# A change to a kernel

A Trainium2 kernel in Tile for eight cores. Each change is traced through the code before it is run; then its result is given, and at the end why.

## The inputs

From the reference program:

~~~python
D_MODEL = 1024
BATCH = 1
SEQ = 1024
DEPTH = 2
N_MIXERS = 4
DN_ALPHA = (2.0 * DEPTH) ** 0.25
DN_BETA = (8.0 * DEPTH) ** -0.25
LN_EPS = 1e-5
GDN_HEADS = 8
GDN_DK = D_MODEL // GDN_HEADS
GDN_DV = D_MODEL // GDN_HEADS
GDN_CONV = 4
GDN_CHUNK = 64
RET_HEADS = 4
RET_DK = D_MODEL // RET_HEADS
RET_DV = 2 * D_MODEL // RET_HEADS
RET_CHUNK = 128
RET_ROPE_BASE = 10000.0
GMLP_CHUNK = 128
GMLP_WIDTH = 2 * D_MODEL
GMLP_GROUPS = 8
SB_HEADS = 16
SB_DH = D_MODEL // SB_HEADS
SB_BLOCK = 128
FFN_HIDDEN = ((8 * D_MODEL // 3 + 255) // 256) * 256
FFN_CONV = 3
kernel_name = 'hybrid_interleaved_gdn_ret_gmlp_sb_trunk'
F32 = jnp.float32
~~~

The reference program's inputs, by name, type and shape, before any split over the cores:

~~~text
x: bfloat16 [1, 1024, 1024]
c: bfloat16 [1, 1024]
cond_w: bfloat16 [1024, 1024]
cond_b: bfloat16 [1024]
ada_w: bfloat16 [2, 1024, 6144]
ada_b: bfloat16 [2, 6144]
ln_g: bfloat16 [2, 2, 1024]
ln_b: bfloat16 [2, 2, 1024]
ffn_up: bfloat16 [2, 1024, 5632]
ffn_conv_w: bfloat16 [2, 3, 2816]
ffn_conv_b: bfloat16 [2, 2816]
ffn_down: bfloat16 [2, 2816, 1024]
gdn_w_in: bfloat16 [1024, 4112]
gdn_conv_w: bfloat16 [4, 3072]
gdn_a_log: bfloat16 [8]
gdn_dt_bias: bfloat16 [8]
gdn_norm_w: bfloat16 [128]
gdn_w_out: bfloat16 [1024, 1024]
ret_w_in: bfloat16 [1024, 6144]
ret_w_out: bfloat16 [2048, 1024]
gmlp_w_in: bfloat16 [1024, 4096]
gmlp_ln_g: bfloat16 [2048]
gmlp_ln_b: bfloat16 [2048]
gmlp_w_s: bfloat16 [8, 128, 128]
gmlp_b_s: bfloat16 [8, 128]
gmlp_w_out: bfloat16 [2048, 1024]
sb_w_in: bfloat16 [1024, 3072]
sb_w_out: bfloat16 [1024, 1024]
~~~

## The kernel

This version passes the check below. Parts that the changes do not touch are left out, as marked.

~~~python
import math
from contextlib import ExitStack
import ml_dtypes
import numpy as np
import concourse.bass as bass
from concourse import mybir
BF = mybir.dt.bfloat16
F32 = mybir.dt.float32
AF = mybir.ActivationFunctionType
OP = mybir.AluOpType
AX = mybir.AxisListType
GROUPS = [list(range(8))]
# ... lines 13 to 32 left out
def _lvmasks():
# ... lines 34 to 36 left out
    for lv in range(1, 7):
        s = 1 << lv
        out.append(-1.0 * (((i // s) % 2 == 1) & (i // (2 * s) == c // s)))
    return np.stack(out, 1)
def _rope():
# ... lines 42 to 46 left out
    for h in range(4):
# ... lines 48 to 50 left out
        tabs.append(np.stack([c * up, s * up, c * dn, s * dn], 1))
    return np.stack(tabs, 0)
def kernel(tc, ins, outs):
    nc = tc.nc
    V, S, P = nc.vector, nc.scalar, nc.gpsimd
# ... lines 56 to 62 left out
    def after(dma, trig):
        tc.add_manual_dep(
            dma.ins,
            trig.ins.name,
# ... lines 67 to 77 left out
    def act_set(name):
        f = S.preload_act_table_set(name)
# ... lines 80 to 82 left out
    def ACT(*a, **k):
        r = S.activation(*a, **k)
        if tab_state["fence"] is not None:
            nosync(r, tab_state["fence"])
        tab_state["used"].append(r)
# ... lines 88 to 110 left out
    with ExitStack() as st:
# ... lines 112 to 149 left out
        P.memset(half[:], -0.5)
        P.memset(phalf[:], 0.5)
        P.memset(vf[:], 0.0)
# ... lines 153 to 157 left out
        wu = pool.tile([128, 8, 2, 352], BF, name="wu", tag="wu", bufs=1)
        pend = []
        def later(out_ap, in_ap):
            pend.append((out_ap, in_ap))
        def feed(trig, n):
            for o, i in pend[:n]:
                after(nc.sync.dma_start(out=o, in_=i), trig)
            del pend[:n]
# ... lines 166 to 170 left out
        def load_wu(l):
            t = wu if l == 0 else pool.tile([128, 8, 2, 352], BF, name="wu", tag="wu", bufs=1)
# ... lines 173 to 177 left out
        def load_wd(l, t):
            dn = ins["ffn_down"][l].rearrange("(r c) n -> c r n", r=8)
            return load_w16(dn[t * 128:t * 128 + (128 if t < 2 else 96)], f"wd{l}{t}")
# ... lines 181 to 186 left out
        def outproj(pairs, py=None, part=(0, 1)):
            if py is None:
                py = ps("py", tag="L")
            a0, a1 = (len(pairs) * part[0]) , (len(pairs) * part[1])
            for i in range(int(round(a0)), int(round(a1))):
                a, w = pairs[i]
                for c in range(8):
                    T.matmul(py[:, c * 64:(c + 1) * 64], lhsT=w[:, c * 128:(c + 1) * 128], rhs=a, start=(i == 0 and c == 0), stop=(i == len(pairs) - 1 and c == 7))
            return py
        def ln_a(py, h, gi):
            py = py[:].rearrange("p (c t) -> p c t", c=8)
            tsq = pool.tile([128, 8, 2, 64], BF, name="tsq", tag="tsq", bufs=2)
            yg = pool.tile([128, 8, 64], F32, name="yg", tag="yg", bufs=1)
            for c4 in range(2):
                cs = slice(c4 * 4, c4 * 4 + 4)
                V.tensor_mul(yg[:, cs], py[:, cs], gcolT[:, gi, cs].unsqueeze(2).to_broadcast([128, 4, 64]))
                V.scalar_tensor_tensor(tsq[:, cs, 0, :], xaT[h][:, cs], ALPHA, yg[:, cs], OP.mult, OP.add)
                S.activation(tsq[:, cs, 1, :], tsq[:, cs, 0, :], AF.Square)
            return tsq
        def ln_b(tsq):
            pst = ps("pst", tag="st")
            for c in range(8):
                T.matmul(pst[:, 0:128], lhsT=meanw[:], rhs=tsq[:, c], start=(c == 0), stop=(c == 7))
            return pst
        def ln_rstd(pst):
            var = pool.tile([128, 64], F32, name="var", tag="var", bufs=2)
            rst = pool.tile([128, 64], F32, name="rst", tag="rst", bufs=2)
            S.activation(var[:], pst[:, 0:64], AF.Square)
            V.tensor_sub(var[:], pst[:, 64:128], var[:])
            ACT(rst[:], var[:], AF.Ln, bias=epst[:, 0:1])
            ACT(rst[:], rst[:], AF.Exp, scale=-0.5)
            return pst[:, 0:64], rst
        def ln_c(tsq, pst, h, gi, stage):
# ... lines 220 to 222 left out
            with tc.collective(replica_groups=GROUPS, shared_outs=[hflat[h][:]], sems=4) as cc:
                mean, rst = ln_rstd(pst)
# ... lines 225 to 228 left out
                for q in range(4):
# ... lines 230 to 234 left out
                    S.activation(mine[:, k, :], xn[:, k, :], AF.Identity, scale=affA[:, stage, k:k + 1], bias=affB[:, stage, k:k + 1])
                    incs.append(cc.remote_dma_broadcast_einops(
                        hT[h][:, :, ks, :].rearrange("p r k t -> p r (k t)"), mine[:, ks, :].rearrange("p k t -> p (k t)"), remote_sem=cc.sems[q], repeat="R p f -> S p R f"))
# ... lines 238 to 243 left out
        def ffn_mm(wu, h, t, ks=range(8), pgu=None):
            w = 128 if t < 2 else 96
            if pgu is None:
                pgu = [ps("pf") for g in range(2)]
            for k in ks:
                for g in range(2):
                    T.matmul(pgu[g][0:w, :], lhsT=wu[:, k, g, t * 128:t * 128 + w], rhs=rhs_(h, k), start=(k == 0), stop=(k == 7))
            return pgu
        def ffn_act(l, fp, pgu, h, t, tails):
# ... lines 253 to 259 left out
            S.copy(gr[0:w, 2:514], pgu[0][0:w, :])
# ... lines 261 to 272 left out
            V.tensor_mul(cc_[0:w, :], pgu[1][0:w, :], cc_[0:w, :])
# ... lines 274 to 282 left out
        def ffn_send(cc, i, rcs, act, h, t):
            w = 128 if t < 2 else 96
            incs = cc.remote_dma_broadcast_einops(rcs[h, t][0:w], act[0:w], remote_sem=cc.sems[i], rearrange="R p S f -> S p R f")
            cc.wait_inc(cc.sems[i], incs, acquire=[rcs[h, t][0:w]])
            return cc.last_trigger
        def ffn_pairs(h, rcs, wd):
            return [(rcs[h, t][0:w, r, :], wd[t][0:w, r, :]) for t, w in ((0, 128), (1, 128), (2, 96)) for r in range(8)]
        fp = st.enter_context(tc.sbuf_pool(name="ffn", bufs=1, reuse_waits="tile"))
        with tc.sbuf_pool(name="gdn", bufs=1) as gp:
# ... lines 292 to 300 left out
            cw = gp.tile([128, 8, 128], BF, name="cw", tag="sq")
# ... lines 302 to 352 left out
            trig0 = gather(rec[:, :, 0:16], part[:, 0:16], "R p f -> S p R f")
# ... lines 354 to 376 left out
            wgo = load_w16(ins["gdn_w_out"].rearrange("(k p) n -> p k n", p=128), "wgo")
            load_wu(0)
            feed(trig0, 8)
# ... lines 380 to 387 left out
            def x_ev(hf, kp, px):
                for k2 in range(2):
# ... lines 390 to 392 left out
                    else:
                        S.activation(hG[hf][:, k, :], px[:, k2 * 512:k2 * 512 + 512], AF.Identity, scale=affA[:, 0, k:k + 1], bias=mod[:, k:k + 1])
# ... lines 395 to 410 left out
            def u_proj(g, hf, eng):
                box = {}
                def unit(k):
                    if k == 0:
                        if hf == 0:
                            raws[g] = gp.tile([128, 1028], BF, name=f"raw{g}")
                            P.memset(raws[g][:, 0:3], 0.0)
                            qkv[g] = gp.tile([128, 1024], BF, name=f"qkv{g}")
                        box["p"] = ps("pr")
                    T.matmul(box["p"][:], lhsT=wg[:, g, k, :], rhs=hG[hf][:, k, :], start=(k == 0), stop=(k == 7))
                    if k == 7:
                        eng(raws[g][:, 3 + hf * 512:515 + hf * 512], box["p"][:])
                return [lambda k=k: unit(k) for k in range(8)]
            diag = gp.tile([128, 12, 128], BF, name="diag")
            def u_conv(g, hf, log=False):
                box = {}
                def unit(j):
                    if j == 0:
                        box["p"] = ps("pc")
                    pc = box["p"]
                    T.matmul(pc[:], lhsT=diag[:, g * 4 + j, :], rhs=raws[g][:, hf * 512 + j:hf * 512 + j + 512], start=(j == 0), stop=(j == 3))
                    if j == 3:
                        th = gp.tile([128, 512], F32, name="th", tag="th", bufs=2)
                        o = qkv[g][:, hf * 512:hf * 512 + 512]
                        if log:
                            ACT(th[:], pc[:], AF.Exp, scale=-2.0)
                            V.tensor_scalar(th[:], th[:], 1e30, 1.0, OP.min, OP.add)
                            ACT(th[:], th[:], AF.Ln)
                            ACT(th[:], th[:], AF.Exp, scale=-1.0)
                            V.scalar_tensor_tensor(o, th[:], 2.0, pc[:], OP.mult, OP.mult)
                        else:
                            ACT(th[:], pc[:], AF.Tanh)
                            V.scalar_tensor_tensor(o, th[:], 1.0, pc[:], OP.add, OP.mult)
                return [lambda j=j: unit(j) for j in range(4)]
            def run(us):
                for u in us:
                    u()
            queue = []
            def F(n):
                for _ in range(min(n, len(queue))):
# ... lines 451 to 458 stand in the diff
                        for k in range(8):
                            T.matmul(pz[:, n2 * 130:n2 * 130 + 130], lhsT=tok_(n, k), rhs=wz[:, k, :], start=(k == 0), stop=(k == 7))
                    n0 = 4 * hf + 2 * h2
                    pz3 = pz[:, 0:260].rearrange("p (n c) -> p n c", n=2)
                    V.tensor_copy(ab[:, n0:n0 + 2, :], pz3[:, :, 128:130])
                    S.copy(zs[:, n0:n0 + 2, :], pz3[:, :, 0:128])
            def zsilu(hf):
                z4 = zs[:, 4 * hf:4 * hf + 4, :]
                th = gp.tile([128, 512], F32, name="th", tag="th", bufs=2)
                ACT(th[:].rearrange("p (n d) -> p n d", n=4), z4, AF.Tanh, scale=0.5)
                V.scalar_tensor_tensor(z4, th[:].rearrange("p (n d) -> p n d", n=4), 1.0, z4, OP.add, OP.mult)
                P.tensor_mul(z4, z4, nwh[:].unsqueeze(1).to_broadcast([128, 4, 128]))
            def bc4(a, hf):
                return a[:, 4 * hf:4 * hf + 4].unsqueeze(2).to_broadcast([128, 4, 128])
            av, nv, eb1, sp, g_ = small("av"), small("nv"), small("eb1"), small("sp"), small("g_")
            ngc, gls, egl, ekd, egc, nk = small("ngc"), small("gls"), small("egl"), small("ekd"), small("egc"), small("nk")
            sn, den = small("sn"), small("den")
            ssq, rms, ssqq = small("ssq"), small("rms"), small("ssqq")
            ghl = gp.tile([128, 2, 8], BF, name="ghl")
            rgs = {}
            def decay_a(hf):
                h = slice(4 * hf, 4 * hf + 4)
                V.tensor_scalar_add(av[:, h], ab[:, h, 0], dtb[:])
                S.activation(nv[:, h], av[:, h], AF.Abs)
                ACT(nv[:, h], nv[:, h], AF.Exp, scale=-1.0)
                ACT(nv[:, h], nv[:, h], AF.Ln, bias=1.0)
                ACT(eb1[:, h], ab[:, h, 1], AF.Exp, scale=-1.0)
# ... lines 486 to 493 left out
            def decay_b(hf):
                h = slice(4 * hf, 4 * hf + 4)
                pgc = ps("pgc", tag="L")
                for i in range(2):
                    T.matmul(pgc[:, 0:4], lhsT=msk[:, 0, :], rhs=ghl[:, i, h], start=(i == 0), stop=(i == 1))
                for i in range(2):
                    T.matmul(pgc[:, 8:12], lhsT=onesb, rhs=ghl[:, i, h], start=(i == 0), stop=(i == 1))
                V.tensor_scalar_mul(ngc[:, h], pgc[:, 0:4], -1.0)
                V.tensor_copy(gls[:, h], pgc[:, 8:12])
                p2 = ps("pgb2")
                for i in range(2):
                    T.matmul(p2[:], lhsT=onesb, rhs=rgs[hf][i][:], start=(i == 0), stop=False)
                T.matmul(p2[:], lhsT=ident, rhs=msk[:, 3, :].unsqueeze(1).to_broadcast([128, 4, 128]), start=False, stop=True)
                for n in range(hf * 4, hf * 4 + 4):
                    ACT(emi[:, n, :], p2[:, (n % 4) * 128:(n % 4) * 128 + 128], AF.Exp, bias=ngc[:, n:n + 1])
            egbs = {}
            def decay_c(hf):
                h = slice(4 * hf, 4 * hf + 4)
                p1 = ps("pgb")
                for i in range(2):
                    T.matmul(p1[:], lhsT=onesb, rhs=rgs[hf][i][:], start=(i == 0), stop=(i == 1))
                ACT(egc[:, h], ngc[:, h], AF.Exp, scale=-1.0)
                ACT(egl[:, h], gls[:, h], AF.Exp)
                V.tensor_add(ekd[:, h], gls[:, h], ngc[:, h])
                ACT(ekd[:, h], ekd[:, h], AF.Exp)
                egbs[hf] = gp.tile([128, 512], BF, name="egb", tag="egb", bufs=2)
                ACT(egbs[hf][:], p1[:], AF.Exp)
                V.tensor_scalar_mul(egc[:, h], egc[:, h], -1.0)
# ... lines 522 to 524 left out
            def gram(hf):
# ... lines 526 to 539 left out
                P.tensor_tensor(nk[:, h], den[:, h], phalf[:, 0:4], OP.pow)
                for n in range(4 * hf, 4 * hf + 4):
                    V.scalar_tensor_tensor(AT[:, n, :], pa[:, (n % 4) * 128:(n % 4) * 128 + 128], sn[:, n:n + 1], emi[:, n, :], OP.mult, OP.mult)
            def inv_a(hf):
                am = gp.tile([128, 4, 128], BF, name="am", tag="am", bufs=1)
                V.tensor_mul(am[:], AT[:, hf * 4:hf * 4 + 4, :], msk[:, 2, :].unsqueeze(1).to_broadcast([128, 4, 128]))
                tt = gp.tile([128, 512], BF, name=f"TT{hf}")
                V.tensor_sub(tt[:].rearrange("p (n d) -> p n d", n=4), ib, am[:])
                TT[hf] = tt
                return am
            def inv_b(hf, am):
                tm = gp.tile([128, 512], BF, name=f"Tm{hf}")
                pt0 = ps("pt0", BF, 1024)
                for n in range(4):
                    T.transpose(pt0[:, n * 128:(n + 1) * 128], am[:, n, :], ident)
                V.tensor_sub(tm[:].rearrange("p (n d) -> p n d", n=4), ib, pt0[:, 0:512].rearrange("p (n d) -> p n d", n=4))
                Tm[hf] = tm
# ... lines 557 to 559 left out
            def inv_u(hf, lv):
                s = 1 << lv
                U = gp.tile([128, 512], BF, name="U", tag="U", bufs=3)
                V.memset(U[:], 0.0)
                pu = ps("pu")
                for n in range(4):
                    T.matmul(pu[:, n * 64:(n + 1) * 64], lhsT=AT[:, hf * 4 + n, :], rhs=sel(Tm[hf][:], 0, s, n), start=True, stop=True)
                V.tensor_mul(
                    U[:].rearrange("p (n m two s) -> p n m two s", n=4, two=2, s=s)[:, :, :, 0, :],
                    pu[:, 0:256].rearrange("p (n m s) -> p n m s", n=4, s=s),
                    lvm[:, lv - 1, :].rearrange("p (m s) -> p m s", s=s).unsqueeze(1).to_broadcast([128, 4, 64 // s, s]),
                )
                return U
            def inv_t(hf, lv, U):
                s = 1 << lv
                if lv < 6:
                    pt1 = ps("pt1")
                    for n in range(4):
                        T.matmul(pt1[:, n * 64:(n + 1) * 64], lhsT=TT[hf][:, n * 128:(n + 1) * 128], rhs=sel(U[:], 0, s, n), start=True, stop=True)
                    tsel = sel(Tm[hf][:], 0, s)
                    V.tensor_add(tsel, tsel, pt1[:, 0:256].rearrange("p (m s) -> p m s", s=s))
                pt2 = ps("pt2")
                for n in range(4):
                    T.matmul(pt2[:, n * 64:(n + 1) * 64], lhsT=U[:, n * 128:(n + 1) * 128], rhs=sel(TT[hf][:], 1, s, n), start=True, stop=False)
                    T.matmul(pt2[:, n * 64:(n + 1) * 64], lhsT=ident, rhs=sel(TT[hf][:], 1, s, n), start=False, stop=True)
                S.copy(sel(TT[hf][:], 1, s), pt2[:, 0:256].rearrange("p (m s) -> p m s", s=s))
            kp_ = gp.tile([128, 8, 128], BF, name="kp")
            xaT = [pool.tile([128, 8, 64], BF, name="xaT", tag=f"xaT{h}", bufs=2) for h in range(2)]
            nwh = gp.tile([128, 128], BF, name="nwh")
            def f_k(hf):
                h = slice(4 * hf, 4 * hf + 4)
                pk = ps("pk", BF, 1024)
                for n in range(4):
                    T.transpose(pk[:, n * 128:(n + 1) * 128], qkv[1][:, (4 * hf + n) * 128:(4 * hf + n + 1) * 128], ident)
                kt = gp.tile([128, 4, 128], BF, name="kt", tag="kt", bufs=1)
                S.copy(kt[:], pk[:, 0:512].rearrange("p (n d) -> p n d", n=4))
                P.tensor_mul(kxbv[:, h, 0:128], kt[:], bc4(egc, hf))
                P.tensor_mul(kp_[:, h], kt[:], bc4(ekd, hf))
            def f_v(hf):
                h = slice(4 * hf, 4 * hf + 4)
                pk = ps("pvt", BF, 1024)
                for n in range(4):
                    T.transpose(pk[:, n * 128:(n + 1) * 128], qkv[2][:, (4 * hf + n) * 128:(4 * hf + n + 1) * 128], ident)
                V.tensor_mul(kxbv[:, h, 128:256], pk[:, 0:512].rearrange("p (n d) -> p n d", n=4), bc4(nk, hf))
            def f_q1(hf):
                h = slice(4 * hf, 4 * hf + 4)
# ... lines 606 to 612 stand in the diff
                    T.matmul(pb[:, (n % 4) * 128:(n % 4) * 128 + 128], lhsT=kT[:, n * 128:(n + 1) * 128], rhs=qT[:, n * 128:(n + 1) * 128], start=True, stop=True)
                V.tensor_mul(PT[:, h, :], pb[:].rearrange("p (n d) -> p n d", n=4), emi[:, h, :])
                return sq
            def f_q2(hf, sq):
                h = slice(4 * hf, 4 * hf + 4)
                pq = ps("pq")
                for n in range(4):
                    T.matmul(pq[:, n:n + 1], lhsT=sq[:, n * 128:(n + 1) * 128], rhs=onesb[:, 0:1], start=True, stop=True)
                V.tensor_scalar(ssqq[:, h], pq[:, 0:4], 1e-6, 1.28e-4, OP.add, OP.mult)
            def f_x():
                pk = ps("pxr", BF, 1024)
                for k in range(8):
                    T.transpose(pk[:, k * 128:(k + 1) * 128], xres[:, k * 128:(k + 1) * 128], ident)
                for h in range(2):
                    S.copy(xaT[h][:], pk[:].rearrange("p (n h d) -> p n h d", n=8, h=2)[:, :, h, :])
            def f_vec():
                pv3 = ps("pv3", BF)
                T.transpose(pv3[:, 0:64], vb[:], ident[0:64, 0:64])
                for t in range(3):
                    w = 128 if t < 2 else 96
                    T.transpose(pv3[0:w, 128 + t * 16:144 + t * 16], vf[:, t * 128:t * 128 + w], ident[0:16, 0:16])
                V.tensor_copy(vcol[:], pv3[:, 0:64])
                V.tensor_copy(fcol[:, 0:2], pv3[:, 128:160].rearrange("p (t c) -> p t c", t=2))
                V.tensor_copy(fcol[0:96, 2], pv3[0:96, 160:176])
            hold = {}
            mvs = {}
            def mv(q):
                pm2 = ps("pm2")
                matvecs(q, pm2, 0)
                V.tensor_copy(part[:, 16 * q:16 * q + 16], pm2[:, 0:16])
            def mv_send():
                mvs["trig"] = gather(rec[:, :, 16:96], part[:, 16:96], "R p f -> S p R f")
            def ops_a(hf):
                for h2 in (2 * hf, 2 * hf + 1):
                    pw = ps("pw")
                    for n in (2 * h2, 2 * h2 + 1):
                        T.matmul(pw[:, (n % 2) * 256:(n % 2) * 256 + 256], lhsT=TT[n // 4][:, (n % 4) * 128:(n % 4) * 128 + 128], rhs=kxbv[:, n, :], start=True, stop=True)
                    for n in (2 * h2, 2 * h2 + 1):
                        pws = pw[:, (n % 2) * 256:(n % 2) * 256 + 256]
                        if n % 2 == 0:
                            V.tensor_scalar_mul(wv[:, n, :], pws, sn[:, n:n + 1])
                        else:
                            S.mul(wv[:, n, :], pws, sn[:, n:n + 1])
            def ops_x(hf):
# ... lines 657 to 659 left out
                S.copy(XT[:, hf * 4:hf * 4 + 4, :], px2[:].rearrange("p (n d) -> p n d", n=4))
# ... lines 661 to 666 left out
            ga = [gp.tile([128, 8, 64], BF, name=f"ga{h}") for h in range(2)]
            oss = gp.tile([128, 4, 128], BF, name="oss", bufs=1)
            Sbs = []
            def chain(n, Sf):
# ... lines 671 to 675 left out
                Sf2 = gp.tile([128, 128], F32, name="Sf", tag="Sf", bufs=2)
# ... lines 677 to 679 left out
                else:
                    V.scalar_tensor_tensor(Sb[:], Sf[:], egl[:, n:n + 1], pc_, OP.mult, OP.add)
                    V.scalar_tensor_tensor(Sf2[:], Sf[:], egl[:, n:n + 1], pc_, OP.mult, OP.add)
                Sbs.append(Sb)
                return Sf2
            def post_a(h):
# ... lines 686 to 693 left out
                S.activation(sqo[:], po[:], AF.Square)
                V.tensor_reduce(ssq[:, b:b + 4], sqo[:].rearrange("p (n d) -> p n d", n=4), AX.X, OP.add)
                V.scalar_tensor_tensor(rms[:, b:b + 4], ssq[:, b:b + 4], 1.0 / 128, ssqq[:, b:b + 4], OP.mult, OP.add)
                if h == 0:
                    P.tensor_tensor(rms[:, b:b + 4], rms[:, b:b + 4], half[:, 0:4], OP.pow)
                else:
                    ACT(rms[:, b:b + 4], rms[:, b:b + 4], AF.Ln)
                    ACT(rms[:, b:b + 4], rms[:, b:b + 4], AF.Exp, scale=-0.5)
                for m in range(b, b + 4):
                    cm = slice((m % 4) * 128, (m % 4) * 128 + 128)
                    V.scalar_tensor_tensor(oss[:, m % 4, :], po[:, cm], rms[:, m:m + 1], zs[:, m, :], OP.mult, OP.mult)
            def post_b(h):
                pg2 = ps("pg2", BF, 1024)
                for m in range(4):
                    T.transpose(pg2[:, m * 128:m * 128 + 128], oss[:, m, :], ident)
                S.copy(go[h][:].rearrange("p s t -> p (s t)"), pg2[:, 0:512])
                return a2a(ga[h][:], go[h][:], "R p S f -> S p R f")
            def mods():
                V.tensor_reduce(mod[:, 16:96], rec[:, :, 16:96].rearrange("p r f -> p f r"), AX.X, OP.add)
                V.tensor_add(mod[:, 16:96], mod[:, 16:96], vac[:, 16:96])
                for i in range(4):
                    c0 = (16, 40, 64, 88)[i]
                    V.tensor_scalar_add(gcolT[:, i, :], mod[:, c0:c0 + 8], 1.0)
                for stg, (lnrow, shc) in {1: (0, 24), 2: (1, 48), 3: (2, 72)}.items():
                    gcol = vcol[:, lnrow * 8:lnrow * 8 + 8]
                    bcol = vcol[:, 32 + lnrow * 8:32 + lnrow * 8 + 8]
                    sc = gp.tile([128, 8], F32, name="sc1p", tag="sc1p", bufs=2)
                    V.tensor_scalar_add(sc[:], mod[:, shc + 8:shc + 16], 1.0)
                    V.tensor_mul(affA[:, stg, :], gcol, sc[:])
                    V.tensor_mul(affB[:, stg, :], bcol, sc[:])
# ... lines 724 to 730 stand in the diff
            V.tensor_copy(dcol[:], pv2[:, 0:12])
            for m in (4, 5, 6, 7, 8, 9, 10, 11, 0, 1, 2, 3):
                P.tensor_scalar(diag[:, m, :], ident, dcol[:, m:m + 1], 0.5, OP.mult, OP.mult)
            run(u_proj(1, 0, S.copy))
            pxs = [x_tr(1, kp) for kp in range(2)]
            run(u_conv(1, 0, log=True))
            decay_b(0)
            for kp in range(2):
                x_ev(1, kp, pxs[kp])
            pxs = [x_tr(1, kp) for kp in range(2, 4)]
            scr = wbig.tile([128, 8192], BF, name="scr", tag="w")
            kxbv = scr[:, 0:2048].rearrange("p (n d) -> p n d", n=8)
            PT = scr[:, 7168:8192].rearrange("p (n d) -> p n d", n=8)
            qg = scr[:, 6144:7168]
# ... lines 745 to 763 stand in the diff
                inv_t(0, lv, U)
# ... lines 765 to 827 stand in the diff
            wr = ins["ret_w_in"].rearrange("(k p) n -> p k n", p=128)
            wqk = rw.tile([128, 8, 2, 256], BF, name="wqk")
            wvg = rw.tile([128, 8, 2, 256], BF, name="wvg")
            tab = rw.tile([128, 4, 1024], BF, name="tab")
            if True:
                for g in range(2):
                    later(wqk[:, :, g, :], wr[:, :, bass.ds(hp * 256 + g * 1024, 256)])
                for g in range(2):
                    later(wvg[:, :, g, :], wr[:, :, bass.ds(pid * 256 + 2048 + g * 2048, 256)])
                for g in range(2):
                    later(tab[:, 2 * g:2 * g + 2, :], roped[bass.ds(hp, 1)].rearrange("o p f t -> p (o f) t")[:, 2 * g:2 * g + 2, :])
                wro = [load_w16(ins["ret_w_out"].rearrange("(k p) n -> p k n", p=128)[:, 0:8], "wro0")]
                pgu = ffn_mm(wu, 0, 2)
                acts[0, 2] = ffn_act(0, fp, pgu, 0, 2, tails)
                hts = [(0, 0), (0, 1), (0, 2), (1, 0), (1, 1), (1, 2)]
                with ffn_coll(rcs, hts) as cc:
                    for i, (h, t) in enumerate(hts):
                        if h == 1:
                            pgu = ffn_mm(wu, h, t)
                            acts[h, t] = ffn_act(0, fp, pgu, h, t, tails)
                        feed(ffn_send(cc, i, rcs, acts[h, t], h, t), (2, 2, 2, 2, 2, 0)[i])
                py0 = outproj(ffn_pairs(0, rcs, wd))
                tsq0 = ln_a(py0, 0, 1)
                py1 = outproj(ffn_pairs(1, rcs, wd), None, (0, 2 / 3))
                pst = ln_b(tsq0)
                outproj(ffn_pairs(1, rcs, wd), py1, (2 / 3, 1))
                trig = ln_c(tsq0, pst, 0, 1, 2)
                tsq1 = ln_a(py1, 1, 1)
            with tc.sbuf_pool(name="ret", bufs=1, reuse_waits="tile") as rp_:
# ... lines 857 to 860 left out
                def new_mo(h):
                    mo[h] = [rp_.tile([128, 8, 2, 64], BF, name=f"mo{h}{g}", tag=f"mo{g}", bufs=1) for g in range(2)]
                mr = [[rp_.tile([128, 8, 2, 64], BF, name=f"mr{h}{g}") for g in range(2)] for h in range(2)]
                def ret_qk(h, g):
# ... lines 865 to 870 left out
                    for d in range(2):
                        ev_ = S.copy(raws[d][:], pr2[d][:])
                    feed(ev_, 2)
# ... lines 874 to 880 left out
                def ret_vp(h, d):
# ... lines 882 to 885 left out
                    feed(S.copy(vT[:], pv_[:]), 1)
# ... lines 887 to 892 left out
                def ret_g(h, d):
                    pg_ = ps("pg_")
                    for k in range(8):
                        T.matmul(pg_[:], lhsT=wvg[:, k, 1, d * 128:d * 128 + 128], rhs=rhs_(h, k), start=(k == 0), stop=(k == 7))
                    return pg_
                def ret_ga(h, d, pg_):
                    e_ = rp_.tile([128, 512], F32, name="ge", tag="ge", bufs=2)
                    ACT(e_[:], pg_[:], AF.Exp, scale=-1.0)
                    V.tensor_scalar(e_[:], e_[:], 1e30, 1.0, OP.min, OP.add)
                    ACT(e_[:], e_[:], AF.Ln)
                    ACT(e_[:], e_[:], AF.Exp, scale=-1.0)
                    V.tensor_mul(mo[h][1][:, :, d, :], e_[:].rearrange("p (s t) -> p s t", s=8), pg_[:].rearrange("p (s t) -> p s t", s=8))
                def ret_coll(h, g, n):
                    src = mo[h][g][:].rearrange("p s d t -> p s (d t)")
                    feed(a2a(mr[h][g][:].rearrange("p s d t -> p s (d t)"), src, "R p S f -> S p R f"), n)
                def ret_scores(h):
                    sts = []
                    for j in range(4 * h + 4):
# ... lines 911 to 913 left out
                        pst = ps("psc")
                        for d in range(2):
                            T.matmul(pst[:, 0:w], lhsT=kr[d][:, j * 128:(j + 1) * 128], rhs=qr[d][:, i0:i0 + w], start=(d == 0), stop=(d == 1))
                        if j >= 4 * h:
                            V.tensor_mul(stl[:, 0:128], pst[:, 0:128], msk[:, 0, :])
                            if w > 128:
                                S.copy(stl[:, 128:w], pst[:, 128:w])
                        else:
                            (S.copy if j % 2 else V.tensor_copy)(stl[:], pst[:])
                        sts.append((stl, w))
                    return sts
                def ret_o(h, sts):
                    for d in range(2):
# ... lines 927 to 929 left out
                        (V.tensor_copy if d else S.copy)(mo[h][0][:, :, d, :], po[:].rearrange("p (s t) -> p s t", s=8))
                def std_sq(h):
                    ro = mr[h][0][:].rearrange("p s d t -> p (s d) t")
                    sq = rp_.tile([128, 16, 64], BF, name="rsq", tag="rsq", bufs=1)
                    for u in range(2):
                        S.activation(sq[:, 8 * u:8 * u + 8], ro[:, 8 * u:8 * u + 8], AF.Square)
                    return sq
                def std_stat(h, sq):
                    ro = mr[h][0][:].rearrange("p s d t -> p (s d) t")
                    pst = ps("pstr", tag="st")
                    p4 = pst[:].rearrange("p (a h t) -> p a h t", a=2, h=4)
                    for a, src in ((0, ro), (1, sq)):
                        for hd in range(4):
                            for c in range(4):
                                T.matmul(p4[:, a, hd, :], lhsT=meanr[:], rhs=src[:, 4 * hd + c, :], start=(c == 0), stop=(c == 3))
                    return p4
                def std_fin(h, p4):
# ... lines 947 to 950 left out
                    S.activation(var[:], p4[:, 0], AF.Square)
                    V.tensor_sub(var[:], p4[:, 1], var[:])
# ... lines 953 to 955 left out
                    for u in range(4):
                        cs = slice(4 * u, 4 * u + 4)
                        V.tensor_sub(xh[:, cs], ro[:, cs], p4[:, 0, u].unsqueeze(1).to_broadcast([128, 4, 64]))
                        V.tensor_mul(xh[:, cs], xh[:, cs], rst[:, u].unsqueeze(1).to_broadcast([128, 4, 64]))
                        V.tensor_mul(xh[:, cs], xh[:, cs], rgt[:, cs])
                    return [(xh[:, k, :], wro[k // 8][:, k % 8, :]) for k in range(16)]
                new_mo(0)
                ret_qk(0, 0)
                pst = ln_b(tsq1)
                ret_qk(0, 1)
                trig = ln_c(tsq1, pst, 1, 1, 2)
                wro.append(load_w16(ins["ret_w_out"].rearrange("(k p) n -> p k n", p=128)[:, 8:16], "wro1"))
                wu1 = load_wu(1)
                wd = [load_wd(1, t) for t in range(2)]
                feed(trig, 2)
                v0 = ret_vp(0, 0)
                v1 = ret_vp(0, 1)
                ret_vt(0, 0, v0)
                s0 = ret_scores(0)
                ret_ga(0, 0, ret_g(0, 0))
                ret_vt(0, 1, v1)
                ret_ga(0, 1, ret_g(0, 1))
                ret_o(0, s0)
                ret_coll(0, 1, 1)
                ret_coll(0, 0, 2)
                ret_qk(1, 0)
# ... lines 982 to 1019 stand in the diff
                pgu = ffn_mm(wu1, 0, 2)
                acts[0, 2] = ffn_act(1, fp, pgu, 0, 2, tails)
        with tc.sbuf_pool(name="fin", bufs=1, reuse_waits="tile") as lp:
            with ffn_coll(rcs, hts) as cc:
                for i, (h, t) in enumerate(hts):
                    if h == 1:
                        pgu = ffn_mm(wu1, h, t)
                        acts[h, t] = ffn_act(1, fp, pgu, h, t, tails)
                    feed(ffn_send(cc, i, rcs, acts[h, t], h, t), (2, 2, 2, 2, 2, 9)[i])
            def fin(tsq, pst, h):
                yT = lp.tile([128, 8, 64], BF, name=f"yT{h}")
                yo = lp.tile([64, 1024], BF, name=f"yo{h}")
                ev = lp.tile([64, 8, 1024], BF, name=f"ev{h}")
                with tc.collective(replica_groups=GROUPS, shared_outs=[ev[:]], sems=2) as cc:
                    mean, rst = ln_rstd(pst)
                    incs = []
                    pt = ps("ptf", BF, 1024)
                    for u in range(2):
                        cs = slice(4 * u, 4 * u + 4)
                        V.tensor_sub(yT[:, cs], tsq[:, cs, 0, :], mean.unsqueeze(1).to_broadcast([128, 4, 64]))
                    for q in range(2):
                        ks = slice(4 * q, 4 * q + 4)
                        V.tensor_mul(yT[:, ks], yT[:, ks], rst[:].unsqueeze(1).to_broadcast([128, 4, 64]))
                        for k in range(4 * q, 4 * q + 4):
                            if k % 2 == 0:
                                V.tensor_scalar(yT[:, k, :], yT[:, k, :], vcol[:, 24 + k:25 + k], vcol[:, 56 + k:57 + k], OP.mult, OP.add)
                            else:
                                S.activation(yT[:, k, :], yT[:, k, :], AF.Identity, scale=vcol[:, 24 + k:25 + k], bias=vcol[:, 56 + k:57 + k])
                            T.transpose(pt[0:64, k * 128:(k + 1) * 128], yT[:, k, :], ident)
                        sl = slice(q * 512, q * 512 + 512)
                        (S.copy if q else V.tensor_copy)(yo[:, sl], pt[0:64, sl])
                        incs.append(cc.remote_dma_broadcast_einops(ev[:, :, sl], yo[:, sl], remote_sem=cc.sems[q], repeat="R p f -> S p R f"))
# ... lines 1052 to 1056 left out
            py0 = outproj(ffn_pairs(0, rcs, wd))
            tsq0 = ln_a(py0, 0, 3)
            py1 = outproj(ffn_pairs(1, rcs, wd), None, (0, 2 / 3))
            pst = ln_b(tsq0)
            outproj(ffn_pairs(1, rcs, wd), py1, (2 / 3, 1))
            fin(tsq0, pst, 0)
            tsq1 = ln_a(py1, 1, 3)
            pst = ln_b(tsq1)
            fin(tsq1, pst, 1)
~~~

## The check

Each version is built for the chip and then run in the instruction-level simulator with its race detector on. The run must end, and the outputs must be finite and agree with the reference within bounds. A version can fail by a data race, a semaphore race, a deadlock, NaN or inf, wrong values, a read of memory that it has not written, or a refusal by the build. The simulator fills memory that was never written with NaN and refuses most reads of bytes that still belong to an earlier tile. Tile gives a tile its slot at its first write; tiles of one tag take their slots in the order in which the code first writes them, while other ready work may be reordered; a deadlock over slots is found when the kernel is built.

## Change 1, to the kernel above

~~~diff
--- before.py
+++ after.py
@@ -451,8 +451,8 @@
                     queue.pop(0)()
             ab = gp.tile([128, 8, 2], F32, name="ab")
             zs = gp.tile([128, 8, 128], BF, name="zs")
-            def zab(hf):
-                for h2 in range(2):
+            def zab(hf, h2):
+                if True:
                     pz = ps("pz")
                     for n2 in range(2):
                         n = 4 * hf + 2 * h2 + n2
@@ -606,7 +606,7 @@
                 hh = slice(512 * hf, 512 * hf + 512)
                 qT, kT = qkv[0], qkv[1]
                 sq = gp.tile([128, 512], BF, name="sq", tag="sq", bufs=1)
-                P.tensor_mul(sq[:], qT[:, hh], qT[:, hh])
+                S.activation(sq[:], qT[:, hh], AF.Square)
                 V.tensor_mul(qg[:, hh], qT[:, hh], egbs[hf][:])
                 pb = ps("pb")
                 for n in range(hf * 4, hf * 4 + 4):
@@ -724,7 +724,8 @@
                     V.tensor_add(affB[:, stg, :], affB[:, stg, :], mod[:, shc:shc + 8])
                 V.tensor_copy(lnG[:], vcol[:, 0:32])
                 V.tensor_copy(lnH[:], vcol[:, 32:64])
-            zab(0)
+            for h2 in range(2):
+                zab(0, h2)
             decay_a(0)
             pv2 = ps("pv2", BF)
             T.transpose(pv2[:, 0:12], vg[:], ident[0:12, 0:12])
@@ -745,19 +746,22 @@
             wv = scr[:, 2048:4096].rearrange("p (n d) -> p n d", n=8)
             XT = scr[:, 4096:5120].rearrange("p (n d) -> p n d", n=8)
             QT = scr[:, 5120:6144].rearrange("p (n d) -> p n d", n=8)
-            run(u_proj(2, 0, S.copy))
+            queue += u_proj(2, 0, S.copy)
+            F(6)
             gram(0)
             for kp in range(2):
                 x_ev(1, kp + 2, pxs[kp])
             am = inv_a(0)
-            zab(1)
+            F(2)
             decay_c(0)
+            zab(1, 0)
             inv_b(0, am)
+            zab(1, 1)
             decay_a(1)
             act_set("exp_and_others")
             P.tensor_scalar(nwh[:], nw[:], 0.5, 1.0, OP.mult, OP.mult)
-            queue += u_conv(2, 0) + [lambda: f_k(0)] + u_proj(0, 0, S.copy) + [lambda: f_v(0)] + u_conv(0, 0)
-            queue += u_proj(1, 1, S.copy) + [lambda: hold.update(sq=f_q1(0))] + u_conv(1, 1) + [lambda: f_q2(0, hold["sq"])]
+            queue += u_conv(2, 0) + [lambda: f_k(0)] + u_proj(1, 1, S.copy) + [lambda: f_v(0)] + [lambda q=q: mv(q) for q in range(1, 4)] + u_conv(1, 1)
+            queue += [lambda q=q: mv(q) for q in range(4, 6)] + [mv_send, lambda: decay_b(1), lambda: decay_c(1), lambda: (gram(1), hold.update(am=inv_a(1)))] + u_proj(0, 0, S.copy) + [lambda: f_k(1), lambda: inv_b(1, hold["am"])]
             for lv in range(1, 7):
                 U = inv_u(0, lv)
                 F(3)
@@ -765,63 +769,67 @@
                 F(3 if lv < 6 else 2)
                 if lv == 2:
                     zsilu(0)
+                    zsilu(1)
+            wd = [load_wd(0, t) for t in range(2)]
             F(len(queue))
+            feed(mvs["trig"], 6)
             ops_a(0)
-            queue += [lambda q=q: mv(q) for q in range(1, 6)] + [mv_send]
-            queue += u_proj(2, 1, S.copy) + u_conv(2, 1) + [lambda: f_k(1)] + u_proj(0, 1, S.copy) + [lambda: f_v(1)] + u_conv(0, 1) + [lambda: hold.update(sq=f_q1(1))]
-            queue += [f_vec, f_x, lambda: f_q2(1, hold["sq"])]
-            decay_b(1)
+            U = inv_u(1, 1)
             Sf = chain(0, None)
+            run(u_conv(0, 0))
+            inv_t(1, 1, U)
             ops_x(0)
-            gram(1)
+            p21 = u_proj(2, 1, S.copy)
+            queue += [lambda: hold.update(sq=f_q1(0))] + p21[:4] + [lambda: f_q2(0, hold["sq"])] + p21[4:]
+            F(1)
+            U = inv_u(1, 2)
+            Sf = chain(1, Sf)
             F(2)
-            Sf = chain(1, Sf)
             ops_q(0)
-            am = inv_a(1)
-            F(4)
+            inv_t(1, 2, U)
             Sf = chain(2, Sf)
+            F(2)
+            U = inv_u(1, 3)
+            F(2)
+            post_a(0)
+            inv_t(1, 3, U)
+            queue += u_conv(2, 1) + u_proj(0, 1, S.copy) + [lambda: f_v(1)] + u_conv(0, 1) + [f_vec, f_x, lambda: hold.update(sq=f_q1(1)), lambda: f_q2(1, hold["sq"])]
             F(3)
-            post_a(0)
-            wd = [load_wd(0, t) for t in range(3)]
-            feed(mvs["trig"], 4)
-            inv_b(1, am)
-            decay_c(1)
-            zsilu(1)
-            for lv in range(1, 7):
+            for lv in range(4, 7):
                 U = inv_u(1, lv)
                 F(3)
-                if lv == 3:
-                    feed(post_b(0), 2)
+                if lv == 5:
+                    feed(post_b(0), 0)
                 inv_t(1, lv, U)
                 F(3)
+            ops_a(1)
             F(len(queue))
             act_set("natural_log_exp_and_others")
-            ops_a(1)
-            mods()
-            py0 = outproj([(ga[0][:, k, :], wgo[:, k, :]) for k in range(8)])
-            tsq0 = ln_a(py0, 0, 0)
             ops_x(1)
             Sf = chain(3, Sf)
             ops_q(1)
             Sf = chain(4, Sf)
+            mods()
+            py0 = outproj([(ga[0][:, k, :], wgo[:, k, :]) for k in range(8)])
+            Sf = chain(5, Sf)
+            Sf = chain(6, Sf)
+            tsq0 = ln_a(py0, 0, 0)
+            post_a(1)
             pst = ln_b(tsq0)
             feed(ln_c(tsq0, pst, 0, 0, 1), 2)
-            Sf = chain(5, Sf)
-            Sf = chain(6, Sf)
-            post_a(1)
             rcs = ffn_rc(fp)
             tails = {}
             acts = {}
+            feed(post_b(1), 0)
             pgu = ffn_mm(wu, 0, 0)
-            feed(post_b(1), 2)
             acts[0, 0] = ffn_act(0, fp, pgu, 0, 0, tails)
-            pgu = ffn_mm(wu, 0, 1, range(2))
             py1 = outproj([(ga[1][:, k, :], wgo[:, k, :]) for k in range(8)])
             tsq1 = ln_a(py1, 1, 0)
-            ffn_mm(wu, 0, 1, range(2, 7), pgu)
+            pgu = ffn_mm(wu, 0, 1, range(6))
             pst = ln_b(tsq1)
-            ffn_mm(wu, 0, 1, range(7, 8), pgu)
-            feed(ln_c(tsq1, pst, 1, 0, 1), 2)
+            ffn_mm(wu, 0, 1, range(6, 8), pgu)
+            wd.append(load_wd(0, 2))
+            feed(ln_c(tsq1, pst, 1, 0, 1), 4)
             acts[0, 1] = ffn_act(0, fp, pgu, 0, 1, tails)
         hp = pid // 2
         with tc.sbuf_pool(name="retw", bufs=1, reuse_waits="tile") as rw:
@@ -982,38 +990,35 @@
                 ret_qk(1, 1)
                 sq0 = std_sq(0)
                 p4 = std_stat(0, sq0)
+                pgs = [ret_g(1, 0), ret_g(1, 1)]
+                op0 = std_fin(0, p4)
+                new_mo(1)
+                for d in range(2):
+                    ret_ga(1, d, pgs[d])
                 v0 = ret_vp(1, 0)
-                op0 = std_fin(0, p4)
+                ret_coll(1, 1, 1)
                 v1 = ret_vp(1, 1)
                 ret_vt(1, 0, v0)
                 s1 = ret_scores(1)
-                new_mo(1)
                 ret_vt(1, 1, v1)
                 ret_o(1, s1)
-                ret_coll(1, 0, 2)
+                ret_coll(1, 0, 1)
                 py0 = outproj(op0)
                 tsq0 = ln_a(py0, 0, 2)
-                pgs = [ret_g(1, 0)]
+                sq1 = std_sq(1)
                 pst = ln_b(tsq0)
-                pgs.append(ret_g(1, 1))
                 trig = ln_c(tsq0, pst, 0, 2, 3)
-                for d in range(2):
-                    ret_ga(1, d, pgs[d])
-                ret_coll(1, 1, 1)
-                sq1 = std_sq(1)
                 p4 = std_stat(1, sq1)
                 op1 = std_fin(1, p4)
                 wd.append(load_wd(1, 2))
                 rcs = ffn_rc(fp)
                 tails = {}
                 acts = {}
-                pgu = ffn_mm(wu1, 0, 0)
-                act_first = pgu
                 py1 = outproj(op1)
                 tsq1 = ln_a(py1, 1, 2)
-                pgu1 = ffn_mm(wu1, 0, 1, range(4))
+                act_first = ffn_mm(wu1, 0, 0)
                 pst = ln_b(tsq1)
-                ffn_mm(wu1, 0, 1, range(4, 8), pgu1)
+                pgu1 = ffn_mm(wu1, 0, 1)
                 trig = ln_c(tsq1, pst, 1, 2, 3)
                 acts[0, 0] = ffn_act(1, fp, act_first, 0, 0, tails)
                 acts[0, 1] = ffn_act(1, fp, pgu1, 0, 1, tails)
~~~

### Trace

1. Hunks in order.
 - `zab(hf, h2)` does one half per call; PSUM tile `pz`, buffers `ab`, `zs`.
 - `f_q1` squares on ScalarE; tile `sq`, tag "sq", one slot.
 - Two `zab(0, h2)` calls replace `zab(0)`.
 - `u_proj(2, 0)` is queued and popped 6 + 2 around `gram(0)`; `zab(1, *)` moves around `inv_b(0, am)`; the long queue is rebuilt so that half 1's decay, gram and inverse set-up run under half 0's inverse.
 - Half 1's levels start beside `chain(0..2)`; `wd` loads split 2 + 1; feed counts change; `post_a(1)`, `mods`, `py0` and `post_b(1)` move.
 - Retention: `ret_g(1, *)`, `new_mo(1)` and `ret_coll(1, 1, 1)` move earlier; `ret_coll(1, 0, ...)` feeds 1 instead of 2; `ffn_mm(wu1, ...)` moves after `ln_a`.

2. `zab(1, 0)` and `zab(1, 1)` cover n = 4,5 and 6,7 with `n0 = 4 * hf + 2 * h2` = 4 and 6. They come after `x_ev(1, kp + 2, ...)`, which finishes `hG[1]`. `decay_a(1)` reads `ab[:, 4:8, :]` after both. It uses Ln and stands before `act_set("exp_and_others")`. Complete.

3. `S.activation(sq[:], qT[:, hh], AF.Square)`: SBUF bf16 in and out, legal on ScalarE. `AF.Square` is already used unfenced in `ln_a`. Can another "sq" tile come between `f_q1(0)` and `f_q2(0)`? The code between is `p21[:4]`, `inv_u(1,2)`, `chain(1)`, `ops_q(0)`, `inv_t`, `chain(2)` and `inv_u(1,3)`; `gram(1)` has run already. The printed parts allocate no "sq"; the `chain` and `ops_q` heads are left out.

4. `u_proj(2, 0)`: F(6) runs k = 0..5, F(2) runs k = 6,7 and the ScalarE evacuation, leaving the queue empty. Its bank stays open while `gram(0)` takes others and `pxs` holds two. Could slots cycle? `x_ev` needs only `pxs`, so those two free independently of `gram`; the remaining two matmuls need no new bank. No wait leads back.

5. The long queue has 4 + 1 + 8 + 1 + 3 + 4 = 21 units, then 2 + 4 = 27, then 8 + 2 = 37. The six levels pop 5·6 + 5 = 35, and `F(len(queue))` pops `f_k(1)` and `inv_b(1, ...)`. Order inside: `u_conv(2,0)` before `f_v(0)`; `u_proj(1,1)` before `u_conv(1,1)` before `gram(1)`; `decay_b(1)` writes `emi` before `gram(1)` reads it; `decay_c(1)` writes `egc`, `ekd` before `f_k(1)`. `hold["am"]` is set before `inv_b(1, ...)`. Tag "am" has one slot, and `inv_b(0, am)` read the old tile earlier. "egb" has two slots for two halves. `mvs["trig"]` exists, since `mv_send` is unit 24.

6. `zsilu(1)` at lv == 2 needs `zs[:, 4:8]` and `nwh`; both are written above the loop. Closed.

7. Half 1's start: `inv_u(1, 1)` reads `Tm[1]` and `AT[:, 4:8]`, set by units 27 and 37. `run(u_conv(0, 0))` follows `u_proj(0, 0)`. Then F(1) pops `f_q1(0)`, F(2) `p21[0..1]`, F(2) `p21[2..3]`, F(2) `f_q2(0)` and `p21[4]`, then `post_a(0)`. So `ssqq[:, 0:4]` is written before `post_a(0)` reads it, `PT` and `qg` before `ops_q(0)`, and chains 0,1,2 precede it.

8. `ops_x(0)` now stands before `f_q1(0)`. Does it read `PT` or `qg`? Its matmuls (lines 657-659) are left out; the printed line only evacuates `XT`, and `ops_q(0)`, the separate function, stays after `f_q1(0)`. Nothing printed makes a fault.

9. `p21` holds its bank across `ops_q`, two `inv_t`, `chain(2)`, `inv_u`, `f_q2` and `post_a(0)`. Must those wait on it? They take and free other banks of the pool; none needs the open bank itself, and slots come from a free pool, not a strict rotation. The tag counts sit in left-out lines. No cycle in what is printed.

10. `ops_a(1)` now comes before `F(len(queue))`. It reads `kxbv[:, 4:8, 0:256]`; the upper half is from `f_v(1)`. F(3) before the loop takes `p21[5..7]`. The loop pops 3·6 = 18: `u_conv(2,1)` 4, `u_proj(0,1)` 8, then `f_v(1)` as number 13. It ran in time. The leftovers `f_x`, `f_q1(1)`, `f_q2(1)` drain before `ops_q(1)`, `ln_a` and `post_a(1)`.

11. `post_b(0)` at lv == 5 reads `oss` before `post_a(1)` rewrites it; the single tile is tracked. `chain(3..6)` keep their order, and `post_a(1)` follows `chain(6)`. `mods()` precedes `ln_a(py0, 0, 0)`, the reader of `gcolT`. `py0` stays live over `chain(5)` and `chain(6)`, but its reader `ln_a` does not depend on them, so even a shared slot gives no cycle.

12. Feeds are the sharpest risk: an unfed `later` leaves weights unwritten. Before: 8 + 4 + 2 + 2 + 2 + 2 = 20. After: 8 + 6 + 0 + 2 + 0 + 4 = 20. Before `py0` both have fed 14 and before `ffn_mm(wu, 0, 0)` both 16; `wgo` and `wu` are first in the list. The left-out loaders fit four pieces each: 8 = `wgo` + `wu`, 6 + 2 = two `wd`, 4 = the third. Ten more feeds precede `outproj(ffn_pairs(0, rcs, wd))`.

13. Retention feeds from `wro1` on: 2+1+1+1+2+2+2+1+1 = 13, plus 1 + 1 = 15, formerly 16. With four pieces each, `wro1` and `wu1` need 8, met before `outproj(op0)` and `ffn_mm(wu1, 0, 0)`. Seven of eight `wd` pieces follow; the one left plus four of `load_wd(1, 2)` make 5, and the final loop feeds 2 five times before its `outproj`. The lost feed is made up.

14. `new_mo(1)` with one slot per tag: `ret_ga(1, d)` writes `mo[1][1]` after `ret_coll(0, 1, 1)` read `mo[0][1]`; `ret_o(1, s1)` writes `mo[1][0]` after `ret_coll(0, 0, 2)`. `pgs` holds two banks until `ret_ga`, while `std_fin(0, p4)` uses tag "st". `std_sq(1)` comes after `ret_coll(1, 0, 1)`, and "rsq" was read by `std_stat(0, sq0)`. `std_stat(1)` takes "st" after `ln_c` used the previous tile. `std_fin(1)` rewrites `xh` after `outproj(op0)`.

15. `act_first` and `pgu1` hold four banks across `ln_b`, as many as the earlier version held at that point; `ffn_mm(wu1, 0, ...)` follows the stage 3 `ln_c` on `hT[0]`. Collectives keep one program order on all cores.

16. Weighing: no certain fault is found. The riskiest new read is `ops_a(1)` before the drain, closed by `f_v(1)` being pop 13 of 18; next the shorter feed, closed by the last loop's tens. Residual doubt is slot pressure and left-out bodies. The forecast is a pass.

Verdict before the run: it passes the check (chance of passing: 77 in 100).

### Result

The version passed the check.

## Why change 1 passed

A near version read memory that it had not written, or went out of bounds:

~~~text
concourse.bass_interp.WorkerFailure: Worker process crashed during simulation: 1 (exit code 1), 2 (exit code 1), 3 (exit code 1), 4 (exit code 1), 5 (exit code 1), 6 (exit code 1), 7 (exit code 1), 8 (exit code 1)
Worker 1 raised RuntimeError: Attempt to read data for sbuf tensor ssqq_355 (id: 71) accessed memory that's uninitialized
(The other workers' errors are in this exception's `raised`, and on stderr.)
~~~

From that version to this one:

~~~diff
--- before.py
+++ after.py
@@ -780,5 +780,6 @@
             inv_t(1, 1, U)
             ops_x(0)
-            queue += [lambda: hold.update(sq=f_q1(0))] + u_proj(2, 1, S.copy) + [lambda: f_q2(0, hold["sq"])]
+            p21 = u_proj(2, 1, S.copy)
+            queue += [lambda: hold.update(sq=f_q1(0))] + p21[:4] + [lambda: f_q2(0, hold["sq"])] + p21[4:]
             F(1)
             U = inv_u(1, 2)
~~~

The tightest place is `post_a(0)`, which adds `ssqq[:, b:b + 4]` into `rms`. That column group is written only by `f_q2(0)`, a queued closure whose instructions are issued only when `F` pops it.

After `queue += [lambda: hold.update(sq=f_q1(0))] + p21[:4] + [lambda: f_q2(0, hold["sq"])] + p21[4:]`, the pops before `post_a(0)` are F(1), F(2), F(2), F(2), seven in all. `f_q1(0)` is pop 1, `p21[:4]` pops 2 to 5, `f_q2(0)` pop 6 and `p21[4]` pop 7. The write therefore stands one pop ahead of the read.

The near version put all eight `u_proj(2, 1, S.copy)` units before `f_q2(0)`, making it pop 10. Seven pops reached only six projection units, so `post_a(0)` read unwritten bytes, as the message says: "ssqq_355 (id: 71) accessed memory that's uninitialized". The differing lines are just that queue, which pins the cause.

The rule comes from the code and the message: Tile orders a read after writes already issued, and cannot order it after a closure still in the queue. Half 1 has no such margin problem: `F(len(queue))` drains `f_q2(1)` before `post_a(1)`.

On a chip. No chip run of this version is shown, and a pass in the simulator leaves that open.

The trace in hindsight. The forecast was right. Step 7 decided it: it ran the pops and placed "`ssqq[:, 0:4]`" before `post_a(0)`, though step 16 named `ops_a(1)` as the riskiest read.

Step 15 is false: "`act_first` and `pgu1` hold four banks across `ln_b`". `pgu1 = ffn_mm(wu1, 0, 1)` now follows `pst = ln_b(tsq1)`, so only `act_first`, two banks, is held there; four are held from then into `ln_c`. The earlier version did hold four.

Steps 3, 8 and 9 leaned on left-out bodies or tag counts; steps 12 and 13 guessed four pieces per load. The pass settles that no slot deadlock stops the build of this version and no unfed weight stops it in the simulator; the piece counts stay unconfirmed.

To carry over. When work is reordered in a hand-popped queue of closures, count the pops before each direct call and confirm that the closure writing each buffer it reads has already been popped.
